# A change to a kernel

A Trainium2 kernel in Tile for eight cores. Each change is traced through the code before it is run; then its result is given, and at the end why.

## The inputs

From the reference program:

~~~python
D_MODEL = 1024
BATCH = 1
SEQ = 512
DEPTH = 1
PLE_DIM = 256
SSD_WIDTH = D_MODEL // 2
ATT_WIDTH = D_MODEL - SSD_WIDTH
MIX_WIDTH = SSD_WIDTH + ATT_WIDTH
SSD_HEAD_DIM = 64
SSD_HEADS = SSD_WIDTH // SSD_HEAD_DIM
SSD_GROUPS = 2
SSD_STATE = 128
SSD_CONV = 4
SSD_CHUNK = 128
SSD_CONV_CH = SSD_WIDTH + 2 * SSD_GROUPS * SSD_STATE
SSD_NORM_EPS = 1e-5
ATT_HEAD_DIM = 64
ATT_HEADS = ATT_WIDTH // (2 * ATT_HEAD_DIM)
Q_BLOCK = 128
SUBLN_EPS = 1e-5
OFF_Z = 0
OFF_XBC = OFF_Z + SSD_WIDTH
OFF_DT = OFF_XBC + SSD_CONV_CH
OFF_Q = OFF_DT + SSD_HEADS
OFF_K = OFF_Q + ATT_WIDTH
OFF_V = OFF_K + ATT_WIDTH
IN_PROJ = OFF_V + ATT_WIDTH
N_EXPERTS = 32
TOP_K = 4
D_EXPERT = D_MODEL
SWIGLU_LIMIT = 7.0
SWIGLU_ALPHA = 1.702
EXPERT_BLOCK = 128
NORM_EPS = 1e-6
kernel_name = 'hybrid_ssd_diffattn_moe_ple'
~~~

The reference program's inputs, by name, type and shape, before any split over the cores:

~~~text
x: bfloat16 [1, 512, 1024]
p: bfloat16 [1, 1, 512, 256]
g_mix: bfloat16 [1, 1024]
w_in: bfloat16 [1, 1024, 3080]
conv_w: bfloat16 [1, 4, 1024]
conv_b: bfloat16 [1, 1024]
dt_bias: bfloat16 [1, 8]
a_log: bfloat16 [1, 8]
d_skip: bfloat16 [1, 8]
ssd_norm_w: bfloat16 [1, 512]
lam_q1: bfloat16 [1, 64]
lam_k1: bfloat16 [1, 64]
lam_q2: bfloat16 [1, 64]
lam_k2: bfloat16 [1, 64]
subln_w: bfloat16 [1, 128]
w_out: bfloat16 [1, 1024, 1024]
g_ffn: bfloat16 [1, 1024]
w_router: bfloat16 [1, 1024, 32]
b_router: bfloat16 [1, 32]
w_up: bfloat16 [1, 32, 1024, 2048]
b_up: bfloat16 [1, 32, 2048]
w_down: bfloat16 [1, 32, 1024, 1024]
b_down: bfloat16 [1, 32, 1024]
g_ple: bfloat16 [1, 1024]
w_ple_gate: bfloat16 [1, 1024, 1024]
w_ple_proj: bfloat16 [1, 256, 1024]
g_final: bfloat16 [1024]
~~~

## The kernel

This version passes the check below.

~~~python
import numpy as np
import ml_dtypes
import concourse.bass as bass
from concourse import mybir
ALL = ("core_a", "core_b", "hbm")
F32 = mybir.dt.float32
BF = mybir.dt.bfloat16
ACT = mybir.ActivationFunctionType
OP = mybir.AluOpType
AX = mybir.AxisListType
GROUPS = [list(range(8))]
NEG = -1.0e30
def input_shard_spec():
    return {
        "p": (None, None, ALL, None),
        "w_up": (None, ALL, None, None),
        "b_up": (None, ALL, None),
        "w_down": (None, ALL, None, None),
        "dt_bias": (None, ALL),
        "a_log": (None, ALL),
        "d_skip": (None, ALL),
    }
def _consts():
    i = np.arange(128)
    ident = np.eye(128)
    tri = (i[:, None] <= i[None, :]).astype(np.float64)
    tris = (i[:, None] < i[None, :]).astype(np.float64)
    ones = np.ones((128, 128))
    neg = np.where(i[:, None] <= i[None, :], 0.0, NEG)
    iota1 = np.broadcast_to(i[None, :] + 1.0, (128, 128))
    pair = (i[:, None] % 64 == i[None, :] % 64).astype(np.float64)
    p = i % 64
    r, ii = p // 32, p % 32
    xx = np.arange(160)
    maskw = np.where(xx[None, :] <= (64 * r + ii + 32)[:, None], 0.0, NEG)
    id2 = (i[:, None] % 64 == np.arange(64)[None, :]).astype(np.float64)
    parts = dict(ident=ident, tri=tri, tris=tris, ones=ones, neg=neg, iota1=iota1, pair=pair, maskw=maskw, id2=id2)
    off, o = {}, 0
    for k, v in parts.items():
        off[k] = (o, o + v.shape[1])
        o += v.shape[1]
    return np.concatenate(list(parts.values()), axis=1).astype(ml_dtypes.bfloat16), off
def kernel(tc, ins, outs):
    nc = tc.nc
    out = outs[0]
    V, S, G, T, SY = nc.vector, nc.scalar, nc.gpsimd, nc.tensor, nc.sync
    ds = bass.ds
    ctab, coff = _consts()
    cdram = nc.inline_tensor(ctab, name="ctab")
    cpool = tc.sbuf_pool(name="cpool", bufs=1)
    C = cpool.__enter__()
    wpool = tc.sbuf_pool(name="wpool", bufs=1)
    W = wpool.__enter__()
    psp = tc.psum_pool(name="psp", bufs=1)
    PP = psp.__enter__()
    def ps(dt=F32):
        return PP.tile([128, 512 if dt == F32 else 1024], dt, name="ps", tag="ps", bufs=8)
    spid = SY.partition_id()
    ct = C.tile([128, ctab.shape[1]], BF, name="ct")
    def cc_(k):
        a, b = coff[k]
        return ct[:, a:b]
    ident = cc_("ident")
    smix = tc.sbuf_pool(name="smix", bufs=1)
    M = smix.__enter__()
    sp1 = tc.sbuf_pool(name="sp1", bufs=1)
    P1 = sp1.__enter__()
    x = ins["x"][0]
    x_sb = P1.tile([128, 4, 1024], BF, name="x_sb")
    for a in range(4):
        SY.dma_start(out=x_sb[:, a, :], in_=x[a * 128:(a + 1) * 128, :])
    S.dma_start(out=ct[:], in_=cdram[:, :])
    rows = C.tile([24, 128], BF, name="rows")
    V.memset(rows[:], 0.0)
    S.dma_start(out=rows[0:8, :], in_=ins["g_mix"][0].rearrange("(k p) -> k p", p=128))
    w_in = ins["w_in"][0].rearrange("(k p) n -> p k n", p=128)
    w_sb = P1.tile([128, 8, 769], BF, name="w_sb")
    segs = [
        (128, 256, 1024 + (spid // 4) * 128),
        (256, 384, 1280 + (spid // 4) * 128),
        (0, 64, 512 + spid * 64),
        (64, 128, spid * 64),
        (768, 769, 1536 + spid),
        (640, 768, 2568 + (spid // 2) * 128),
        (512, 640, 2056 + (spid // 2) * 128),
        (384, 512, 1544 + (spid // 2) * 128),
    ]
    with nc.allow_non_contiguous_dma(reason="column slices"):
        for lo, hi, off in segs:
            SY.dma_start(out=w_sb[:, :, lo:hi], in_=w_in[:, :, ds(off, hi - lo)])
    cw, cb = ins["conv_w"][0], ins["conv_b"][:, :]
    SY.dma_start(out=rows[8:12, :], in_=cw[:, ds(512 + (spid // 4) * 128, 128)])
    SY.dma_start(out=rows[12:13, :], in_=cb[:, ds(512 + (spid // 4) * 128, 128)])
    SY.dma_start(out=rows[13:17, :], in_=cw[:, ds(768 + (spid // 4) * 128, 128)])
    SY.dma_start(out=rows[17:18, :], in_=cb[:, ds(768 + (spid // 4) * 128, 128)])
    SY.dma_start(out=rows[18:22, 0:64], in_=cw[:, ds(spid * 64, 64)])
    SY.dma_start(out=rows[22:23, 0:64], in_=cb[:, ds(spid * 64, 64)])
    hv = C.tile([128, 3], BF, name="hv")
    for j, nm in enumerate(("dt_bias", "a_log", "d_skip")):
        S.dma_start(out=hv[:, j:j + 1], in_=ins[nm][0:1, :].partition_broadcast(128) if False else ins[nm][:, :].broadcast_to([128, 1]))
    lamr = C.tile([128, 4, 64], BF, name="lamr")
    for j, nm in enumerate(("lam_q1", "lam_k1", "lam_q2", "lam_k2")):
        S.dma_start(out=lamr[:, j, :], in_=ins[nm][:, :].broadcast_to([128, 64]))
    wu_t, wd_t = [None] * 4, [None] * 4
    def load_wu(e):
        wu_t[e] = W.tile([128, 8, 2048], BF, name="wu", tag="wu", bufs=3)
        src = ins["w_up"][0][e].rearrange("(k p) n -> p k n", p=128)
        for k in range(0, 8, 2):
            SY.dma_start(out=wu_t[e][:, k:k + 2, :], in_=src[:, k:k + 2, :])
    def load_wd(e):
        wd_t[e] = W.tile([128, 8, 1024], BF, name="wd", tag="wd", bufs=2)
        src = ins["w_down"][0][e].rearrange("(k p) n -> p k n", p=128)
        for k in range(0, 8, 4):
            SY.dma_start(out=wd_t[e][:, k:k + 4, :], in_=src[:, k:k + 4, :])
    load_wu(0)
    load_wd(0)
    load_wu(1)
    rows2 = C.tile([40, 256], BF, name="rows2")
    V.memset(rows2[:], 0.0)
    S.dma_start(out=rows2[0:32, :], in_=ins["b_up"][0].rearrange("e (m x) -> (e m) x", x=256))
    rows3 = C.tile([32, 128], BF, name="rows3")
    V.memset(rows3[:], 0.0)
    S.dma_start(out=rows3[0:8, :], in_=ins["g_ple"][0].rearrange("(k p) -> k p", p=128))
    S.dma_start(out=rows3[8:16, :], in_=ins["g_ffn"][0].rearrange("(k p) -> k p", p=128))
    S.dma_start(out=rows3[16:17, :], in_=ins["subln_w"][:, :])
    S.dma_start(out=rows3[17:25, 0:64], in_=ins["ssd_norm_w"][0].rearrange("(k p) -> k p", p=64))
    gf_b = C.tile([128, 512], BF, name="gf_b")
    x_own = C.tile([128, 512], BF, name="x_own")
    gfin2 = ins["g_final"].rearrange("(o d) -> o d", o=1)
    for h in range(2):
        hs = slice(64 * h, 64 * h + 64)
        fs = slice(512 * h, 512 * h + 512)
        S.dma_start(out=gf_b[hs, :], in_=ins["g_ffn"][:, fs].broadcast_to([64, 512]))
        SY.dma_start(out=x_own[hs, :], in_=x[ds(spid * 64, 64), fs])
    wr = C.tile([128, 8, 32], BF, name="wr")
    S.dma_start(out=wr[:], in_=ins["w_router"][0].rearrange("(k p) n -> p k n", p=128))
    br_b = C.tile([64, 32], BF, name="br_b")
    S.dma_start(out=br_b[:], in_=ins["b_router"][:, :].broadcast_to([64, 32]))
    nhalf = C.tile([128, 8], F32, name="nhalf")
    V.memset(nhalf[:], -0.5)
    trif = C.tile([128, 128], F32, name="trif")
    G.tensor_copy(trif[:], cc_("tri"))
    pairf = C.tile([128, 128], F32, name="pairf")
    G.tensor_copy(pairf[:], cc_("pair"))
    def rstd(dst, src, n, eps, parts, cols):
        tmp = M2.tile([128, 8], F32, name="rstd_tmp", tag="rstd_tmp", bufs=2)
        V.tensor_scalar(tmp[0:parts, 0:cols], src, 1.0 / n, eps, OP.mult, OP.add)
        G.tensor_tensor(out=dst, in0=tmp[0:parts, 0:cols], in1=nhalf[0:parts, 0:cols], op=OP.pow)
    M2 = C
    rT = C.tile([128, 24], F32, name="rT")
    pt = ps(BF)
    T.transpose(pt[:, 0:24], rows[:], ident[0:24, 0:24])
    V.tensor_copy(rT[:], pt[:, 0:24])
    cwh = C.tile([128, 15], F32, name="cwh")
    V.tensor_scalar_mul(cwh[:], rT[:, 8:23], 0.5)
    r3T = C.tile([128, 32], F32, name="r3T")
    pt = ps(BF)
    T.transpose(pt[:, 0:32], rows3[:], ident[0:32, 0:32])
    V.tensor_copy(r3T[:], pt[:, 0:32])
    bupT = C.tile([128, 2, 32], F32, name="bupT")
    pt = ps(BF)
    r2v = rows2[:].rearrange("r (p i) -> r i p", i=2)
    for i in range(2):
        T.transpose(pt[:, i * 32:i * 32 + 32], r2v[0:32, i, :], ident[0:32, 0:32])
    V.tensor_copy(bupT[:].rearrange("p i c -> p (i c)"), pt[:, 0:64])
    ss = C.tile([128, 4], F32, name="ss")
    rr = C.tile([128, 4], F32, name="rr")
    xT = P1.tile([128, 8, 512], BF, name="xT")
    tps = [ps(BF) for _ in range(4)]
    for a in range(4):
        junk = M.tile([128, 1024], BF, name="junk", tag="junk", bufs=1)
        if a % 2 == 0:
            S.activation(junk[:], x_sb[:, a, :], ACT.Square, accum_out=ss[:, a:a + 1])
        else:
            V.scalar_tensor_tensor(out=junk[:], in0=x_sb[:, a, :], scalar=1.0, in1=x_sb[:, a, :], op0=OP.mult, op1=OP.mult, accum_out=ss[:, a:a + 1])
        rstd(rr[:, a:a + 1], ss[:, a:a + 1], 1024, 1e-6, 128, 1)
        V.tensor_scalar_mul(x_sb[:, a, :], x_sb[:, a, :], rr[:, a:a + 1])
        for k in range(8):
            o = (k % 2) * 512 + a * 128
            T.transpose(tps[k // 2][:, o:o + 128], x_sb[:, a, k * 128:(k + 1) * 128], ident)
    for k in range(8):
        src = tps[k // 2][:, (k % 2) * 512:(k % 2) * 512 + 512]
        if k % 2 == 0:
            V.tensor_scalar_mul(xT[:, k, :], src, rT[:, k:k + 1])
        else:
            S.activation(xT[:, k, :], src, ACT.Copy, scale=rT[:, k:k + 1])
    def proj(lo, hi):
        p_ = ps()
        for k in range(8):
            T.matmul(p_[0:hi - lo, :], w_sb[:, k, lo:hi], xT[:, k, :], start=(k == 0), stop=(k == 7))
        return p_
    def conv(p_, parts, c0, nm):
        acc = M.tile([128, 512], F32, name="acc_" + nm, tag="cacc", bufs=2)
        th = M.tile([128, 512], F32, name="th_" + nm, tag="cth", bufs=2)
        o = M.tile([parts, 512], BF, name="cv_" + nm)
        S.activation(acc[0:parts, :], p_[0:parts, :], ACT.Identity, scale=cwh[0:parts, c0 + 3:c0 + 4], bias=cwh[0:parts, c0 + 4:c0 + 5])
        for s in (1, 2, 3):
            V.scalar_tensor_tensor(out=acc[0:parts, s:512], in0=p_[0:parts, 0:512 - s], scalar=cwh[0:parts, c0 + 3 - s:c0 + 4 - s], in1=acc[0:parts, s:512], op0=OP.mult, op1=OP.add)
        S.activation(th[0:parts, :], acc[0:parts, :], ACT.Tanh)
        V.scalar_tensor_tensor(out=o[:], in0=th[0:parts, :], scalar=1.0, in1=acc[0:parts, :], op0=OP.add, op1=OP.mult)
        return o
    vps = [ps(), ps()]
    for a in range(4):
        o_ = vps[a // 2][:, (a % 2) * 129:(a % 2) * 129 + 129]
        for k in range(8):
            T.matmul(o_, xT[:, k, a * 128:(a + 1) * 128], w_sb[:, k, 640:769], start=(k == 0), stop=(k == 7))
    v_sb = M.tile([128, 4, 128], BF, name="v_sb")
    dtr = M.tile([128, 4], F32, name="dtr")
    for i in range(2):
        pv = vps[i][:, 0:258].rearrange("p (a n) -> p a n", n=129)
        V.tensor_scalar(dtr[:, 2 * i:2 * i + 2], pv[:, :, 128], hv[:, 0:1], None, OP.add)
        S.copy(v_sb[:, 2 * i:2 * i + 2, :], pv[:, :, 0:128])
    nabs = M.tile([128, 4], F32, name="nabs")
    V.scalar_tensor_tensor(out=nabs[:], in0=dtr[:], scalar=-1.0, in1=dtr[:], op0=OP.mult, op1=OP.min)
    e1 = M.tile([128, 4], F32, name="e1")
    S.activation(e1[:], nabs[:], ACT.Exp)
    al = M.tile([128, 1], F32, name="al")
    S.activation(al[:], hv[:, 1:2], ACT.Exp)
    l1 = M.tile([128, 4], F32, name="l1")
    S.activation(l1[:], e1[:], ACT.Ln, bias=1.0)
    dt = M.tile([128, 4], F32, name="dt")
    V.scalar_tensor_tensor(out=dt[:], in0=dtr[:], scalar=0.0, in1=l1[:], op0=OP.max, op1=OP.add)
    adt = M.tile([128, 4], F32, name="adt")
    V.tensor_scalar(adt[:], dt[:], al[:], -1.0, OP.mult, OP.mult)
    pB = proj(128, 256)
    pC = proj(256, 384)
    pX = proj(0, 128)
    BT = conv(pB, 128, 0, "B")
    CT = conv(pC, 128, 5, "C")
    XTc = conv(pX, 64, 10, "X")
    thz_ = M.tile([128, 512], F32, name="thz", tag="cth", bufs=2)
    thz = thz_[0:64, :]
    S.activation(thz, pX[64:128, :], ACT.Tanh, scale=0.5)
    zc_ = M.tile([128, 512], F32, name="zc", tag="cacc", bufs=2)
    zc = zc_[0:64, :]
    S.copy(zc, pX[64:128, :])
    sz2 = M.tile([64, 512], F32, name="sz2")
    G.tensor_scalar(sz2[:], thz, 1.0, None, OP.add)
    G.tensor_tensor(out=sz2[:], in0=sz2[:], in1=zc, op=OP.mult)
    pa = ps()
    T.matmul(pa[:, 0:4], trif[:], adt[:], start=True, stop=True)
    nacum = M.tile([128, 4], F32, name="nacum")
    V.tensor_scalar_mul(nacum[:], pa[:, 0:4], -1.0)
    adtB = M.tile([128, 4, 128], F32, name="adtB")
    V.tensor_copy(adtB[:], adt[:].unsqueeze(2).to_broadcast([128, 4, 128]))
    pAb = ps()
    for c in range(4):
        T.matmul(pAb[:, c * 128:(c + 1) * 128], adtB[:, c, :], trif[:], start=(c == 0), stop=True, skip_group_check=True)
    eA = M.tile([128, 512], BF, name="eA")
    S.activation(eA[:], pAb[:], ACT.Exp)
    dec = M.tile([128, 4], F32, name="dec")
    alast = M.tile([128, 4], F32, name="alast")
    V.tensor_copy(alast[:], pAb[:].rearrange("p (c l) -> p c l", l=128)[:, :, 127])
    V.tensor_add(dec[:], alast[:], nacum[:])
    S.activation(dec[:], dec[:], ACT.Exp)
    dl = M.tile([128, 4], F32, name="dl")
    S.activation(dl[:], alast[:], ACT.Exp)
    for c in range(4):
        T.matmul(pAb[:, c * 128:(c + 1) * 128], ident, cc_("neg"), start=False, stop=True, skip_group_check=True)
    LT = M.tile([128, 512], BF, name="LT")
    for c in range(4):
        S.activation(LT[:, c * 128:(c + 1) * 128], pAb[:, c * 128:(c + 1) * 128], ACT.Exp, bias=nacum[:, c:c + 1])
    pCB = ps()
    for c in range(4):
        cs = slice(c * 128, (c + 1) * 128)
        T.matmul(pCB[:, cs], BT[:, cs], CT[:, cs], start=True, stop=True)
    MT = M.tile([128, 512], BF, name="MT")
    V.tensor_tensor(out=MT[:], in0=pCB[:], in1=LT[:], op=OP.mult)
    CP = M.tile([128, 512], BF, name="CP")
    V.tensor_tensor(out=CP[:], in0=CT[:], in1=eA[:], op=OP.mult)
    pXT = ps(BF)
    for c in range(4):
        T.transpose(pXT[:, c * 64:(c + 1) * 64], XTc[:, c * 128:(c + 1) * 128], ident[0:64, 0:64])
    Xd = M.tile([128, 4, 64], BF, name="Xd")
    V.tensor_tensor(out=Xd[:], in0=pXT[:, 0:256].rearrange("p (c n) -> p c n", n=64), in1=dt[:].unsqueeze(2).to_broadcast([128, 4, 64]), op=OP.mult)
    Xe = M.tile([128, 4, 64], BF, name="Xe")
    V.tensor_tensor(out=Xe[:], in0=Xd[:], in1=dec[:].unsqueeze(2).to_broadcast([128, 4, 64]), op=OP.mult)
    pBT = ps(BF)
    for c in range(3):
        T.transpose(pBT[:, c * 128:(c + 1) * 128], BT[:, c * 128:(c + 1) * 128], ident)
    Bk = M.tile([128, 384], BF, name="Bk")
    S.copy(Bk[:], pBT[:, 0:384])
    pS = ps()
    for c in range(3):
        T.matmul(pS[:, c * 64:(c + 1) * 64], Bk[:, c * 128:(c + 1) * 128], Xe[:, c, :], start=True, stop=True)
    Hs = M.tile([128, 3, 64], F32, name="Hs")
    Hb = M.tile([128, 3, 64], BF, name="Hb")
    V.tensor_copy(Hs[:, 0, :], pS[:, 0:64])
    for c in (1, 2):
        V.scalar_tensor_tensor(out=Hs[:, c, :], in0=Hs[:, c - 1, :], scalar=dl[:, c:c + 1], in1=pS[:, c * 64:(c + 1) * 64], op0=OP.mult, op1=OP.add)
    V.tensor_copy(Hb[:], Hs[:])
    Dd = M.tile([64, 64], BF, name="Dd")
    V.tensor_scalar(Dd[:], ident[0:64, 0:64], hv[0:64, 2:3], None, OP.mult)
    pY = ps()
    T.matmul(pY[0:64, :], Dd[:], XTc[:], start=True, stop=False, skip_group_check=True)
    for c in range(4):
        cs = slice(c * 128, (c + 1) * 128)
        T.matmul(pY[0:64, cs], Xd[:, c, :], MT[:, cs], start=False, stop=(c == 0), skip_group_check=True)
        if c:
            T.matmul(pY[0:64, cs], Hb[:, c - 1, :], CP[:, cs], start=False, stop=True, skip_group_check=True)
    ysrc = M.tile([64, 512], BF, name="ysrc")
    V.scalar_tensor_tensor(out=ysrc[:], in0=pY[0:64, :], scalar=0.5, in1=sz2[:], op0=OP.mult, op1=OP.mult)
    qd = T.partition_id()
    dvid = V.partition_id()
    msk = M.tile([128, 128], BF, name="msk")
    mw = cc_("maskw")
    V.tensor_copy(msk[:], mw[:, ds(32 - (dvid % 2) * 32, 128)])
    lam2 = M.tile([128, 2, 64], F32, name="lam2")
    V.tensor_tensor(out=lam2[:], in0=lamr[:, 0:4:2, :], in1=lamr[:, 1:4:2, :], op=OP.mult)
    lams = M.tile([128, 2], F32, name="lams")
    V.reduce_sum(lams[:], lam2[:], axis=AX.X)
    S.activation(lams[:], lams[:], ACT.Exp)
    coef = M.tile([128, 1], F32, name="coef")
    V.memset(coef[:], 1.0)
    V.scalar_tensor_tensor(out=coef[64:128, :], in0=lams[64:128, 1:2], scalar=-0.2, in1=lams[64:128, 0:1], op0=OP.add, op1=OP.subtract)
    pK = proj(512, 640)
    kT = M.tile([128, 512], BF, name="kT")
    V.tensor_copy(kT[:], pK[:])
    pQ = ps()
    qoff = (qd % 2) * 32
    for k in range(8):
        xr = xT[:, k, :].rearrange("p (r t) -> p r t", t=64)
        T.matmul(pQ[:, 0:256], w_sb[:, k, 384:512], xr[:, :, ds(qoff, 32)], start=(k == 0), stop=(k == 7))
    qbd = M.tile([128, 4, 2, 64], BF, name="qbd")
    G.memset(qbd[:], 0.0)
    for j in range(2):
        js = slice(64 * j, 64 * j + 64)
        V.tensor_copy(qbd[js, :, j, :], pQ[js, 0:256].rearrange("p (b q) -> p b q", q=64))
    sp1.__exit__(None, None, None)
    sp2 = tc.sbuf_pool(name="sp2", bufs=1, reuse_waits="tile")
    P2 = sp2.__enter__()
    sden = M.tile([128, 4], F32, name="sden")
    nmax = M.tile([128, 4], F32, name="nmax")
    A_t = []
    for b in range(4):
        ext = (b + 1) * 128
        pS_ = ps()
        T.matmul(pS_[:, 0:ext], qbd[:, b, :, :].rearrange("p j q -> p (j q)"), kT[:, 0:ext], start=True, stop=False, skip_group_check=True)
        T.matmul(pS_[:, b * 128:ext], ident, msk[:], start=False, stop=True, skip_group_check=True)
        V.reduce_max(nmax[:, b:b + 1], pS_[:, 0:ext], axis=AX.X)
        V.tensor_scalar_mul(nmax[:, b:b + 1], nmax[:, b:b + 1], -0.125)
        A_b = M.tile([128, ext], BF, name=f"A{b}")
        S.activation(A_b[:, 0:ext], pS_[:, 0:ext], ACT.Exp, scale=0.125, bias=nmax[:, b:b + 1], accum_out=sden[:, b:b + 1])
        A_t.append(A_b)
    rden = M.tile([128, 4], F32, name="rden")
    V.reciprocal(rden[:], sden[:])
    V.tensor_scalar(rden[:], rden[:], coef[:], None, OP.mult)
    pW = [ps(), ps()]
    WT = M.tile([128, 10, 64], BF, name="WT")
    idx = 0
    for b in range(4):
        Db = M.tile([128, 64], BF, name="Db", tag="Db", bufs=4)
        V.tensor_scalar(Db[:], cc_("id2"), rden[:, b:b + 1], None, OP.mult)
        for kt in range(b + 1):
            o_ = pW[0][:, idx * 64:idx * 64 + 64] if idx < 6 else pW[1][:, (idx - 6) * 64:(idx - 6) * 64 + 64]
            T.matmul(o_, A_t[b][:, kt * 128:(kt + 1) * 128], Db[:], start=True, stop=True)
            idx += 1
    V.tensor_copy(WT[:, 0:6, :].rearrange("p a q -> p (a q)"), pW[0][:, 0:384])
    S.copy(WT[:, 6:10, :].rearrange("p a q -> p (a q)"), pW[1][:, 0:256])
    pO = ps()
    idx = 0
    for b in range(4):
        o_ = pO[(b % 2) * 64:(b % 2) * 64 + 64, (b // 2) * 128:(b // 2) * 128 + 128]
        for kt in range(b + 1):
            T.matmul(o_, WT[:, idx, :], v_sb[:, kt, :], start=(kt == 0), stop=(kt == b))
            idx += 1
    oss = M.tile([128, 2], F32, name="oss")
    orr = M.tile([128, 2], F32, name="orr")
    o_sb = M.tile([128, 256], BF, name="o_sb")
    V.tensor_copy(o_sb[:], pO[:, 0:256])
    for i in range(2):
        jk = M.tile([128, 128], BF, name="jk", tag="jk", bufs=2)
        S.activation(jk[:], pO[:, i * 128:(i + 1) * 128], ACT.Square, accum_out=oss[:, i:i + 1])
    rstd(orr[:], oss[:], 128, 1e-5, 128, 2)
    pOT = ps()
    for i in range(2):
        D2 = M.tile([128, 128], BF, name="D2", tag="D2", bufs=2)
        V.tensor_scalar(D2[:], ident, orr[:, i:i + 1], None, OP.mult)
        T.matmul(pOT[:, i * 128:(i + 1) * 128], o_sb[:, i * 128:(i + 1) * 128], D2[:], start=True, stop=True)
    osrc = M.tile([128, 256], BF, name="osrc")
    S.copy(osrc[:], pOT[:, 0:256])
    def exchange(dst, src, n=1, **kw):
        with tc.collective(replica_groups=GROUPS, shared_outs=[dst], sems=1) as cc:
            (recv,) = cc.sems
            inc = cc.remote_dma_broadcast_einops(dst, src, remote_sem=recv, **kw)
            cc.wait_inc(recv, inc, acquire=[dst])
    y_r = C.tile([64, 8, 64], BF, name="y_r")
    o_r = C.tile([128, 8, 32], BF, name="o_r")
    exchange(y_r[:], ysrc[:].rearrange("p (s t) -> p s t", t=64), rearrange="R p S t -> S p R t")
    exchange(o_r[:], osrc[:].rearrange("p (s t) -> p s t", t=32), rearrange="R p S t -> S p R t")
    wos = P2.tile([64, 8, 1024], BF, name="wos")
    woa = P2.tile([128, 4, 1024], BF, name="woa")
    wo = ins["w_out"][0]
    SY.dma_start(out=wos[:], in_=wo[0:512, :].rearrange("(h p) n -> p h n", p=64))
    SY.dma_start(out=woa[:], in_=wo[512:1024, :].rearrange("(h p) n -> p h n", p=128))
    for h in range(8):
        G.tensor_scalar(wos[:, h, :], wos[:, h, :], r3T[0:64, 17 + h:18 + h], 1.0, OP.mult, OP.mult)
    for h in range(4):
        G.tensor_scalar(woa[:, h, :], woa[:, h, :], r3T[:, 16:17], 0.8, OP.mult, OP.mult)
    wrg = C.tile([128, 8, 32], BF, name="wrg")
    for k in range(8):
        G.tensor_scalar(wrg[:, k, :], wr[:, k, :], r3T[:, 8 + k:9 + k], 1.0, OP.mult, OP.mult)
    load_wd(1)
    load_wu(2)
    sq = P2.tile([64, 8, 64], BF, name="sq")
    S.activation(sq[:], y_r[:], ACT.Square)
    pst = ps()
    for g in range(2):
        for h in range(2):
            for j in range(4):
                T.matmul(pst[64 * h:64 * h + 64, g:g + 1], sq[:, 4 * g + j, :], cc_("ones")[0:64, 0:1], start=(j == 0), stop=(j == 3))
    rg = C.tile([128, 2], F32, name="rg")
    rstd(rg[:], pst[:, 0:2], 256, 1e-5, 128, 2)
    pG = [ps(), ps(), ps()]
    for g in range(2):
        for j in range(4):
            for h in range(2):
                T.matmul(pG[g][64 * h:64 * h + 64, :], y_r[:, 4 * g + j, :], wos[:, 4 * g + j, h * 512:(h + 1) * 512], start=(j == 0), stop=(j == 3))
    for j in range(4):
        for h in range(2):
            T.matmul(pG[2][64 * h:64 * h + 64, :], o_r[:, 2 * j:2 * j + 2, :].rearrange("p a t -> p (a t)"), woa[:, j, h * 512:(h + 1) * 512], start=(j == 0), stop=(j == 3))
    x1 = C.tile([128, 512], F32, name="x1")
    V.tensor_tensor(out=x1[:], in0=pG[2][:], in1=x_own[:], op=OP.add)
    for g in range(2):
        V.scalar_tensor_tensor(out=x1[:], in0=pG[g][:], scalar=rg[:, g:g + 1], in1=x1[:], op0=OP.mult, op1=OP.add)
    sp2.__exit__(None, None, None)
    smix.__exit__(None, None, None)
    spe = tc.sbuf_pool(name="spe", bufs=1, reuse_waits="tile")
    E = spe.__enter__()
    M2 = C
    def row_rstd(src, nm):
        jk = E.tile([128, 512], BF, name="jkr", tag="jkr", bufs=1)
        s1 = E.tile([128, 1], F32, name="s1", tag="s1", bufs=2)
        S.activation(jk[:], src, ACT.Square, accum_out=s1[:])
        p_ = ps()
        T.matmul(p_[:, 0:1], pairf[:], s1[:], start=True, stop=True)
        r_ = E.tile([128, 1], F32, name="r_" + nm)
        rstd(r_[:], p_[:, 0:1], 1024, 1e-6, 128, 1)
        return r_
    def transpose_own(src, nm):
        xb = E.tile([128, 512], BF, name="xb_" + nm, tag="xbo", bufs=1)
        S.copy(xb[:], src)
        p_ = ps(BF)
        for kk in range(4):
            T.transpose(p_[:, kk * 128:(kk + 1) * 128], xb[:, kk * 128:(kk + 1) * 128], ident)
        o = E.tile([128, 4, 2, 64], BF, name="xt_" + nm, tag="xto", bufs=1)
        V.tensor_copy(o[:].rearrange("p a b c -> p (a b c)"), p_[:, 0:512])
        return o
    x1T = transpose_own(x1[:], "1")
    r1 = row_rstd(x1[:], "1")
    t_own = E.tile([128, 512], BF, name="t_own")
    V.scalar_tensor_tensor(out=t_own[:], in0=x1[:], scalar=r1[:], in1=gf_b[:], op0=OP.mult, op1=OP.mult)
    t_all = E.tile([128, 8, 512], BF, name="t_all", tag="big8", bufs=2)
    exchange(t_all[:], t_own[:], repeat="R (h p) f -> S (R p) h f", sizes=dict(h=8))
    pl = ps()
    for k in range(8):
        h, kk = k // 4, k % 4
        T.matmul(pl[0:64, 0:32], x1T[:, kk, h, :], wrg[:, k, :], start=(k == 0), stop=(k == 7))
    lg = E.tile([64, 32], F32, name="lg")
    V.scalar_tensor_tensor(out=lg[:], in0=pl[0:64, 0:32], scalar=r1[0:64, :], in1=br_b[:], op0=OP.mult, op1=OP.add)
    m8 = E.tile([64, 8], F32, name="m8")
    V.max(m8[:], lg[:])
    nm0 = E.tile([64, 1], F32, name="nm0")
    V.tensor_scalar_mul(nm0[:], m8[:, 0:1], -1.0)
    V.memset(m8[:, 4:8], -3.0e38)
    lr = E.tile([64, 32], F32, name="lr")
    V.match_replace(out=lr[:], in_to_replace=m8[:], in_values=lg[:], imm_value=-3.0e38)
    ex = E.tile([64, 32], F32, name="ex")
    S.activation(ex[:], lg[:], ACT.Exp, bias=nm0[:])
    mk = E.tile([64, 32], F32, name="mk")
    V.tensor_tensor(out=mk[:], in0=lr[:], in1=lg[:], op=OP.not_equal)
    gs = E.tile([64, 1], F32, name="gs")
    V.scalar_tensor_tensor(out=ex[:], in0=ex[:], scalar=1.0, in1=mk[:], op0=OP.mult, op1=OP.mult, accum_out=gs[:])
    V.reciprocal(gs[:], gs[:])
    gate = E.tile([64, 32], F32, name="gate")
    V.tensor_scalar(gate[:], ex[:], gs[:], None, OP.mult)
    g_t = E.tile([128, 4, 4], F32, name="g_t")
    exchange(g_t[:], gate[:].rearrange("t (s e) -> t s e", e=4), rearrange="R (a p) S e -> S (R p) a e", sizes=dict(a=4))
    mask = E.tile([128, 4, 4], BF, name="mask")
    V.tensor_scalar(mask[:], g_t[:], 0.0, None, OP.is_gt)
    pp_ = ps()
    mf = mask[:].rearrange("p a e -> p (a e)")
    T.matmul(pp_[:, 0:16], cc_("tris"), mf, start=True, stop=False, skip_group_check=True)
    for s in (1, 2, 3):
        T.matmul(pp_[:, 4 * s:16], cc_("ones"), mf[:, 0:16 - 4 * s], start=False, stop=(s == 3), skip_group_check=True)
    pos = E.tile([128, 4, 4], BF, name="pos")
    V.scalar_tensor_tensor(out=pos[:].rearrange("p a e -> p (a e)"), in0=pp_[:, 0:16], scalar=1.0, in1=mf, op0=OP.add, op1=OP.mult)
    gh = E.tile([128, 4, 4], BF, name="gh")
    V.tensor_scalar(gh[:], g_t[:], 0.5, None, OP.mult)
    Pm, GT = [], []
    for e in range(4):
        Pe = E.tile([128, 4, 128], BF, name=f"P{e}")
        V.tensor_tensor(out=Pe[:], in0=cc_("iota1").unsqueeze(1).to_broadcast([128, 4, 128]), in1=pos[:, :, e:e + 1].to_broadcast([128, 4, 128]), op=OP.is_equal)
        Pm.append(Pe)
    y_all = E.tile([128, 4, 1024], BF, name="y_all")
    for e in range(4):
        if e == 1:
            load_wd(2)
            load_wu(3)
        if e == 2:
            load_wd(3)
        px = [ps(), ps()]
        for kd in range(8):
            h, kk = kd // 4, kd % 4
            for a in range(4):
                T.matmul(px[h][:, kk * 128:(kk + 1) * 128], t_all[:, h * 4 + a, kk * 128:(kk + 1) * 128], Pm[e][:, a, :], start=(a == 0), stop=(a == 3))
        xs = E.tile([128, 8, 128], BF, name="xs", tag="xs", bufs=2)
        S.copy(xs[:, 0:4, :].rearrange("p a q -> p (a q)"), px[0][:])
        V.tensor_copy(xs[:, 4:8, :].rearrange("p a q -> p (a q)"), px[1][:])
        Ge = E.tile([128, 4, 128], BF, name="Ge", tag="Ge", bufs=2)
        G.tensor_tensor(out=Ge[:], in0=Pm[e][:], in1=gh[:, :, e:e + 1].to_broadcast([128, 4, 128]), op=OP.mult)
        pgt = ps(BF)
        for a in range(4):
            T.transpose(pgt[:, a * 128:(a + 1) * 128], Ge[:, a, :], ident)
        GTe = E.tile([128, 512], BF, name=f"GT{e}")
        S.copy(GTe[:], pgt[:, 0:512])
        GT.append(GTe)
        act = E.tile([128, 8, 128], BF, name="act", tag="act", bufs=2)
        for hf in range(2):
            pgu = [ps(), ps()]
            for mm in range(4):
                m = hf * 4 + mm
                for i in range(2):
                    for k in range(8):
                        T.matmul(pgu[i][:, mm * 128:(mm + 1) * 128], wu_t[e][:, k, m * 256 + i:(m + 1) * 256:2], xs[:, k, :], start=(k == 0), stop=(k == 7))
            gu = []
            for i in range(2):
                t_ = E.tile([128, 4, 128], BF, name=f"gu{i}", tag=f"gu{i}", bufs=2)
                c0 = e * 8 + hf * 4
                V.tensor_tensor(out=t_[:], in0=pgu[i][:].rearrange("p (m q) -> p m q", q=128), in1=bupT[:, i, c0:c0 + 4].unsqueeze(2).to_broadcast([128, 4, 128]), op=OP.add)
                gu.append(t_)
            V.tensor_scalar(gu[0][:], gu[0][:], 7.0, None, OP.min)
            V.tensor_scalar(gu[1][:], gu[1][:], 7.0, -7.0, OP.min, OP.max)
            th = E.tile([128, 4, 128], BF, name="thm", tag="thm", bufs=2)
            S.activation(th[:], gu[0][:], ACT.Tanh, scale=0.851)
            V.scalar_tensor_tensor(out=gu[0][:], in0=th[:], scalar=1.0, in1=gu[0][:], op0=OP.add, op1=OP.mult)
            V.scalar_tensor_tensor(out=act[:, hf * 4:hf * 4 + 4, :], in0=gu[1][:], scalar=1.0, in1=gu[0][:], op0=OP.add, op1=OP.mult)
        py = [ps(), ps()]
        for f in range(8):
            for h in range(2):
                T.matmul(py[h][:], act[:, f, :], wd_t[e][:, f, h * 512:(h + 1) * 512], start=(f == 0), stop=(f == 7))
        S.copy(y_all[:, e, 0:512], py[0][:])
        V.tensor_copy(y_all[:, e, 512:1024], py[1][:])
    wgp = W.tile([128, 11, 1024], BF, name="wgp", tag="wu", bufs=3)
    wg = wgp[:, 0:8, :]
    wp = wgp[:, 8:10, :]
    bd_sb = wgp[0:32, 10, :]
    SY.dma_start(out=wg, in_=ins["w_ple_gate"][0].rearrange("(k p) n -> p k n", p=128))
    SY.dma_start(out=wp, in_=ins["w_ple_proj"][0].rearrange("(k p) n -> p k n", p=128))
    SY.dma_start(out=bd_sb, in_=ins["b_down"][0])
    gfin_b = E.tile([128, 512], BF, name="gfin_b")
    for h in range(2):
        SY.dma_start(out=gfin_b[64 * h:64 * h + 64, :], in_=gfin2[:, 512 * h:512 * h + 512].broadcast_to([64, 512]))
    p_sb = E.tile([64, 256], BF, name="p_sb")
    SY.dma_start(out=p_sb[:], in_=ins["p"][0, 0])
    for k in range(8):
        G.tensor_scalar(wg[:, k, :], wg[:, k, :], r3T[:, k:k + 1], 1.0, OP.mult, OP.mult)
    ppT = ps(BF)
    for k in range(2):
        T.transpose(ppT[:, k * 64:(k + 1) * 64], p_sb[:, k * 128:(k + 1) * 128], ident[0:64, 0:64])
    pTs = E.tile([128, 128], BF, name="pTs")
    S.copy(pTs[:], ppT[:, 0:128])
    ppp = ps()
    for k in range(2):
        for h in range(2):
            T.matmul(ppp[64 * h:64 * h + 64, :], pTs[:, k * 64:(k + 1) * 64], wp[:, k, h * 512:(h + 1) * 512], start=(k == 0), stop=(k == 1))
    pph = E.tile([128, 512], F32, name="pph")
    S.mul(pph[:], ppp[:], 0.5)
    gb = E.tile([64, 32], BF, name="gb")
    V.tensor_copy(gb[:], gate[:])
    pgb = ps(BF)
    T.transpose(pgb[0:32, 0:64], gb[:], ident[0:64, 0:64])
    gTb = E.tile([32, 64], BF, name="gTb")
    V.tensor_copy(gTb[:], pgb[0:32, 0:64])
    pbd = ps()
    for h in range(2):
        T.matmul(pbd[64 * h:64 * h + 64, :], gTb[:], bd_sb[:, h * 512:(h + 1) * 512], start=True, stop=True)
    x1b = E.tile([128, 512], F32, name="x1b")
    V.tensor_tensor(out=x1b[:], in0=pbd[:], in1=x1[:], op=OP.add)
    acc = E.tile([128, 8, 512], BF, name="acc", tag="big8", bufs=2)
    rc = E.tile([128, 8, 512], BF, name="rc", tag="big8", bufs=2)
    for h in range(2):
        for a in range(4):
            pc = ps()
            for e in range(4):
                T.matmul(pc[:], GT[e][:, a * 128:(a + 1) * 128], y_all[:, e, h * 512:(h + 1) * 512], start=(e == 0), stop=(e == 3))
            if a % 2 == 0:
                S.copy(acc[:, h * 4 + a, :], pc[:])
            else:
                V.tensor_copy(acc[:, h * 4 + a, :], pc[:])
    exchange(rc[:], acc[:], rearrange="R (S p) h f -> S (h p) R f")
    pm = ps()
    for r in range(8):
        T.matmul(pm[:], ident, rc[:, r, :], start=(r == 0), stop=(r == 7))
    x2 = E.tile([128, 512], F32, name="x2")
    V.tensor_tensor(out=x2[:], in0=pm[:], in1=x1b[:], op=OP.add)
    x2T = transpose_own(x2[:], "2")
    r2 = row_rstd(x2[:], "2")
    V.tensor_scalar_mul(r2[:], r2[:], 0.5)
    pgt2 = ps()
    for k in range(8):
        h0, kk = k // 4, k % 4
        for h in range(2):
            T.matmul(pgt2[64 * h:64 * h + 64, :], x2T[:, kk, h0, :], wg[:, k, h * 512:(h + 1) * 512], start=(k == 0), stop=(k == 7))
    sg = E.tile([128, 512], F32, name="sg")
    S.activation(sg[:], pgt2[:], ACT.Tanh, scale=r2[:])
    V.scalar_tensor_tensor(out=sg[:], in0=sg[:], scalar=1.0, in1=pph[:], op0=OP.add, op1=OP.mult)
    V.tensor_add(x2[:], x2[:], sg[:])
    r4 = row_rstd(x2[:], "3")
    o_own = E.tile([128, 512], BF, name="o_own")
    V.scalar_tensor_tensor(out=o_own[:], in0=x2[:], scalar=r4[:], in1=gfin_b[:], op0=OP.mult, op1=OP.mult)
    o_all = E.tile([128, 8, 512], BF, name="o_all", tag="big8", bufs=2)
    exchange(o_all[:], o_own[:], repeat="R p f -> S p R f")
    ov = out[0].rearrange("(r t) n -> t r n", t=64)
    for h in range(2):
        SY.dma_start(out=ov[:, :, h * 512:(h + 1) * 512], in_=o_all[64 * h:64 * h + 64, :, :])
    spe.__exit__(None, None, None)
    psp.__exit__(None, None, None)
    wpool.__exit__(None, None, None)
    cpool.__exit__(None, None, None)
~~~

## The check

Each version is built for the chip and then run in the instruction-level simulator with its race detector on. The run must end, and the outputs must be finite and agree with the reference within bounds. A version can fail by a data race, a semaphore race, a deadlock, NaN or inf, wrong values, a read of memory that it has not written, or a refusal by the build. The simulator fills memory that was never written with NaN and refuses most reads of bytes that still belong to an earlier tile. Tile gives a tile its slot at its first write; tiles of one tag take their slots in the order in which the code first writes them, while other ready work may be reordered; a deadlock over slots is found when the kernel is built. The race detector takes semaphore waits and drains, with what follows from them, as order. Queue order serves between TensorE's matmuls and transposes, except in the row-tile case below; on another engine it does not order a compute instruction's write after an earlier compute instruction's read, whatever the distance. It also counts as data races, when nothing orders them, two engines on one PSUM bank and 32-partition quadrant, reads included; two matmuls from different row tiles of one tiling mode into one bank and quadrant; and two Pool instructions in which different Q7 cores both read or both write the same 16 partitions, the cores being counted from each operand's start partition. A wait on an engine's compute instruction covers its earlier compute instructions. Most reads of SBUF or PSUM bytes last written under another tensor's name are refused, padding included.

## Change 1, to the kernel above

~~~diff
--- before.py
+++ after.py
@@ -5,6 +5,7 @@
 ALL = ("core_a", "core_b", "hbm")
 F32 = mybir.dt.float32
 BF = mybir.dt.bfloat16
+HF = mybir.dt.float16
 ACT = mybir.ActivationFunctionType
 OP = mybir.AluOpType
 AX = mybir.AxisListType
@@ -61,6 +62,8 @@
         a, b = coff[k]
         return ct[:, a:b]
     ident = cc_("ident")
+    identh = C.tile([128, 128], HF, name="identh")
+    V.tensor_copy(identh[:], ident)
     smix = tc.sbuf_pool(name="smix", bufs=1)
     M = smix.__enter__()
     sp1 = tc.sbuf_pool(name="sp1", bufs=1)
@@ -108,7 +111,7 @@
         for k in range(0, 8, 2):
             SY.dma_start(out=wu_t[e][:, k:k + 2, :], in_=src[:, k:k + 2, :])
     def load_wd(e):
-        wd_t[e] = W.tile([128, 8, 1024], BF, name="wd", tag="wd", bufs=2)
+        wd_t[e] = W.tile([128, 8, 1024], BF, name="wd", tag="wd", bufs=1)
         src = ins["w_down"][0][e].rearrange("(k p) n -> p k n", p=128)
         for k in range(0, 8, 4):
             SY.dma_start(out=wd_t[e][:, k:k + 4, :], in_=src[:, k:k + 4, :])
@@ -165,8 +168,9 @@
     V.tensor_copy(bupT[:].rearrange("p i c -> p (i c)"), pt[:, 0:64])
     ss = C.tile([128, 4], F32, name="ss")
     rr = C.tile([128, 4], F32, name="rr")
-    xT = P1.tile([128, 8, 512], BF, name="xT")
-    tps = [ps(BF) for _ in range(4)]
+    xT = P1.tile([128, 8, 512], HF, name="xT")
+    xn = P1.tile([128, 4, 1024], HF, name="xn")
+    tps = [ps(HF) for _ in range(4)]
     for a in range(4):
         junk = M.tile([128, 1024], BF, name="junk", tag="junk", bufs=1)
         if a % 2 == 0:
@@ -174,10 +178,10 @@
         else:
             V.scalar_tensor_tensor(out=junk[:], in0=x_sb[:, a, :], scalar=1.0, in1=x_sb[:, a, :], op0=OP.mult, op1=OP.mult, accum_out=ss[:, a:a + 1])
         rstd(rr[:, a:a + 1], ss[:, a:a + 1], 1024, 1e-6, 128, 1)
-        V.tensor_scalar_mul(x_sb[:, a, :], x_sb[:, a, :], rr[:, a:a + 1])
+        V.tensor_scalar_mul(xn[:, a, :], x_sb[:, a, :], rr[:, a:a + 1])
         for k in range(8):
             o = (k % 2) * 512 + a * 128
-            T.transpose(tps[k // 2][:, o:o + 128], x_sb[:, a, k * 128:(k + 1) * 128], ident)
+            T.transpose(tps[k // 2][:, o:o + 128], xn[:, a, k * 128:(k + 1) * 128], identh[:])
     for k in range(8):
         src = tps[k // 2][:, (k % 2) * 512:(k % 2) * 512 + 512]
         if k % 2 == 0:
@@ -192,7 +196,7 @@
     def conv(p_, parts, c0, nm):
         acc = M.tile([128, 512], F32, name="acc_" + nm, tag="cacc", bufs=2)
         th = M.tile([128, 512], F32, name="th_" + nm, tag="cth", bufs=2)
-        o = M.tile([parts, 512], BF, name="cv_" + nm)
+        o = M.tile([parts, 512], HF, name="cv_" + nm)
         S.activation(acc[0:parts, :], p_[0:parts, :], ACT.Identity, scale=cwh[0:parts, c0 + 3:c0 + 4], bias=cwh[0:parts, c0 + 4:c0 + 5])
         for s in (1, 2, 3):
             V.scalar_tensor_tensor(out=acc[0:parts, s:512], in0=p_[0:parts, 0:512 - s], scalar=cwh[0:parts, c0 + 3 - s:c0 + 4 - s], in1=acc[0:parts, s:512], op0=OP.mult, op1=OP.add)
@@ -204,7 +208,7 @@
         o_ = vps[a // 2][:, (a % 2) * 129:(a % 2) * 129 + 129]
         for k in range(8):
             T.matmul(o_, xT[:, k, a * 128:(a + 1) * 128], w_sb[:, k, 640:769], start=(k == 0), stop=(k == 7))
-    v_sb = M.tile([128, 4, 128], BF, name="v_sb")
+    v_sb = M.tile([128, 4, 128], HF, name="v_sb")
     dtr = M.tile([128, 4], F32, name="dtr")
     for i in range(2):
         pv = vps[i][:, 0:258].rearrange("p (a n) -> p a n", n=129)
@@ -246,7 +250,7 @@
     pAb = ps()
     for c in range(4):
         T.matmul(pAb[:, c * 128:(c + 1) * 128], adtB[:, c, :], trif[:], start=(c == 0), stop=True, skip_group_check=True)
-    eA = M.tile([128, 512], BF, name="eA")
+    eA = M.tile([128, 512], HF, name="eA")
     S.activation(eA[:], pAb[:], ACT.Exp)
     dec = M.tile([128, 4], F32, name="dec")
     alast = M.tile([128, 4], F32, name="alast")
@@ -257,39 +261,39 @@
     S.activation(dl[:], alast[:], ACT.Exp)
     for c in range(4):
         T.matmul(pAb[:, c * 128:(c + 1) * 128], ident, cc_("neg"), start=False, stop=True, skip_group_check=True)
-    LT = M.tile([128, 512], BF, name="LT")
+    LT = M.tile([128, 512], HF, name="LT")
     for c in range(4):
         S.activation(LT[:, c * 128:(c + 1) * 128], pAb[:, c * 128:(c + 1) * 128], ACT.Exp, bias=nacum[:, c:c + 1])
     pCB = ps()
     for c in range(4):
         cs = slice(c * 128, (c + 1) * 128)
         T.matmul(pCB[:, cs], BT[:, cs], CT[:, cs], start=True, stop=True)
-    MT = M.tile([128, 512], BF, name="MT")
+    MT = M.tile([128, 512], HF, name="MT")
     V.tensor_tensor(out=MT[:], in0=pCB[:], in1=LT[:], op=OP.mult)
-    CP = M.tile([128, 512], BF, name="CP")
+    CP = M.tile([128, 512], HF, name="CP")
     V.tensor_tensor(out=CP[:], in0=CT[:], in1=eA[:], op=OP.mult)
-    pXT = ps(BF)
+    pXT = ps(HF)
     for c in range(4):
-        T.transpose(pXT[:, c * 64:(c + 1) * 64], XTc[:, c * 128:(c + 1) * 128], ident[0:64, 0:64])
-    Xd = M.tile([128, 4, 64], BF, name="Xd")
+        T.transpose(pXT[:, c * 64:(c + 1) * 64], XTc[:, c * 128:(c + 1) * 128], identh[0:64, 0:64])
+    Xd = M.tile([128, 4, 64], HF, name="Xd")
     V.tensor_tensor(out=Xd[:], in0=pXT[:, 0:256].rearrange("p (c n) -> p c n", n=64), in1=dt[:].unsqueeze(2).to_broadcast([128, 4, 64]), op=OP.mult)
-    Xe = M.tile([128, 4, 64], BF, name="Xe")
+    Xe = M.tile([128, 4, 64], HF, name="Xe")
     V.tensor_tensor(out=Xe[:], in0=Xd[:], in1=dec[:].unsqueeze(2).to_broadcast([128, 4, 64]), op=OP.mult)
-    pBT = ps(BF)
+    pBT = ps(HF)
     for c in range(3):
-        T.transpose(pBT[:, c * 128:(c + 1) * 128], BT[:, c * 128:(c + 1) * 128], ident)
-    Bk = M.tile([128, 384], BF, name="Bk")
+        T.transpose(pBT[:, c * 128:(c + 1) * 128], BT[:, c * 128:(c + 1) * 128], identh[:])
+    Bk = M.tile([128, 384], HF, name="Bk")
     S.copy(Bk[:], pBT[:, 0:384])
     pS = ps()
     for c in range(3):
         T.matmul(pS[:, c * 64:(c + 1) * 64], Bk[:, c * 128:(c + 1) * 128], Xe[:, c, :], start=True, stop=True)
     Hs = M.tile([128, 3, 64], F32, name="Hs")
-    Hb = M.tile([128, 3, 64], BF, name="Hb")
+    Hb = M.tile([128, 3, 64], HF, name="Hb")
     V.tensor_copy(Hs[:, 0, :], pS[:, 0:64])
     for c in (1, 2):
         V.scalar_tensor_tensor(out=Hs[:, c, :], in0=Hs[:, c - 1, :], scalar=dl[:, c:c + 1], in1=pS[:, c * 64:(c + 1) * 64], op0=OP.mult, op1=OP.add)
     V.tensor_copy(Hb[:], Hs[:])
-    Dd = M.tile([64, 64], BF, name="Dd")
+    Dd = M.tile([64, 64], HF, name="Dd")
     V.tensor_scalar(Dd[:], ident[0:64, 0:64], hv[0:64, 2:3], None, OP.mult)
     pY = ps()
     T.matmul(pY[0:64, :], Dd[:], XTc[:], start=True, stop=False, skip_group_check=True)
@@ -298,7 +302,7 @@
         T.matmul(pY[0:64, cs], Xd[:, c, :], MT[:, cs], start=False, stop=(c == 0), skip_group_check=True)
         if c:
             T.matmul(pY[0:64, cs], Hb[:, c - 1, :], CP[:, cs], start=False, stop=True, skip_group_check=True)
-    ysrc = M.tile([64, 512], BF, name="ysrc")
+    ysrc = M.tile([64, 512], HF, name="ysrc")
     V.scalar_tensor_tensor(out=ysrc[:], in0=pY[0:64, :], scalar=0.5, in1=sz2[:], op0=OP.mult, op1=OP.mult)
     qd = T.partition_id()
     dvid = V.partition_id()
@@ -314,14 +318,14 @@
     V.memset(coef[:], 1.0)
     V.scalar_tensor_tensor(out=coef[64:128, :], in0=lams[64:128, 1:2], scalar=-0.2, in1=lams[64:128, 0:1], op0=OP.add, op1=OP.subtract)
     pK = proj(512, 640)
-    kT = M.tile([128, 512], BF, name="kT")
+    kT = M.tile([128, 512], HF, name="kT")
     V.tensor_copy(kT[:], pK[:])
     pQ = ps()
     qoff = (qd % 2) * 32
     for k in range(8):
         xr = xT[:, k, :].rearrange("p (r t) -> p r t", t=64)
         T.matmul(pQ[:, 0:256], w_sb[:, k, 384:512], xr[:, :, ds(qoff, 32)], start=(k == 0), stop=(k == 7))
-    qbd = M.tile([128, 4, 2, 64], BF, name="qbd")
+    qbd = M.tile([128, 4, 2, 64], HF, name="qbd")
     G.memset(qbd[:], 0.0)
     for j in range(2):
         js = slice(64 * j, 64 * j + 64)
@@ -339,17 +343,17 @@
         T.matmul(pS_[:, b * 128:ext], ident, msk[:], start=False, stop=True, skip_group_check=True)
         V.reduce_max(nmax[:, b:b + 1], pS_[:, 0:ext], axis=AX.X)
         V.tensor_scalar_mul(nmax[:, b:b + 1], nmax[:, b:b + 1], -0.125)
-        A_b = M.tile([128, ext], BF, name=f"A{b}")
+        A_b = M.tile([128, ext], HF, name=f"A{b}")
         S.activation(A_b[:, 0:ext], pS_[:, 0:ext], ACT.Exp, scale=0.125, bias=nmax[:, b:b + 1], accum_out=sden[:, b:b + 1])
         A_t.append(A_b)
     rden = M.tile([128, 4], F32, name="rden")
     V.reciprocal(rden[:], sden[:])
     V.tensor_scalar(rden[:], rden[:], coef[:], None, OP.mult)
     pW = [ps(), ps()]
-    WT = M.tile([128, 10, 64], BF, name="WT")
+    WT = M.tile([128, 10, 64], HF, name="WT")
     idx = 0
     for b in range(4):
-        Db = M.tile([128, 64], BF, name="Db", tag="Db", bufs=4)
+        Db = M.tile([128, 64], HF, name="Db", tag="Db", bufs=4)
         V.tensor_scalar(Db[:], cc_("id2"), rden[:, b:b + 1], None, OP.mult)
         for kt in range(b + 1):
             o_ = pW[0][:, idx * 64:idx * 64 + 64] if idx < 6 else pW[1][:, (idx - 6) * 64:(idx - 6) * 64 + 64]
@@ -366,7 +370,7 @@
             idx += 1
     oss = M.tile([128, 2], F32, name="oss")
     orr = M.tile([128, 2], F32, name="orr")
-    o_sb = M.tile([128, 256], BF, name="o_sb")
+    o_sb = M.tile([128, 256], HF, name="o_sb")
     V.tensor_copy(o_sb[:], pO[:, 0:256])
     for i in range(2):
         jk = M.tile([128, 128], BF, name="jk", tag="jk", bufs=2)
@@ -374,18 +378,18 @@
     rstd(orr[:], oss[:], 128, 1e-5, 128, 2)
     pOT = ps()
     for i in range(2):
-        D2 = M.tile([128, 128], BF, name="D2", tag="D2", bufs=2)
+        D2 = M.tile([128, 128], HF, name="D2", tag="D2", bufs=2)
         V.tensor_scalar(D2[:], ident, orr[:, i:i + 1], None, OP.mult)
         T.matmul(pOT[:, i * 128:(i + 1) * 128], o_sb[:, i * 128:(i + 1) * 128], D2[:], start=True, stop=True)
-    osrc = M.tile([128, 256], BF, name="osrc")
+    osrc = M.tile([128, 256], HF, name="osrc")
     S.copy(osrc[:], pOT[:, 0:256])
     def exchange(dst, src, n=1, **kw):
         with tc.collective(replica_groups=GROUPS, shared_outs=[dst], sems=1) as cc:
             (recv,) = cc.sems
             inc = cc.remote_dma_broadcast_einops(dst, src, remote_sem=recv, **kw)
             cc.wait_inc(recv, inc, acquire=[dst])
-    y_r = C.tile([64, 8, 64], BF, name="y_r")
-    o_r = C.tile([128, 8, 32], BF, name="o_r")
+    y_r = C.tile([64, 8, 64], HF, name="y_r")
+    o_r = C.tile([128, 8, 32], HF, name="o_r")
     exchange(y_r[:], ysrc[:].rearrange("p (s t) -> p s t", t=64), rearrange="R p S t -> S p R t")
     exchange(o_r[:], osrc[:].rearrange("p (s t) -> p s t", t=32), rearrange="R p S t -> S p R t")
     wos = P2.tile([64, 8, 1024], BF, name="wos")
@@ -393,11 +397,12 @@
     wo = ins["w_out"][0]
     SY.dma_start(out=wos[:], in_=wo[0:512, :].rearrange("(h p) n -> p h n", p=64))
     SY.dma_start(out=woa[:], in_=wo[512:1024, :].rearrange("(h p) n -> p h n", p=128))
+    wosh, woah = wos[:].bitcast(HF), woa[:].bitcast(HF)
     for h in range(8):
-        G.tensor_scalar(wos[:, h, :], wos[:, h, :], r3T[0:64, 17 + h:18 + h], 1.0, OP.mult, OP.mult)
+        G.tensor_scalar(wosh[:, h, :], wos[:, h, :], r3T[0:64, 17 + h:18 + h], 1.0, OP.mult, OP.mult)
     for h in range(4):
-        G.tensor_scalar(woa[:, h, :], woa[:, h, :], r3T[:, 16:17], 0.8, OP.mult, OP.mult)
-    wrg = C.tile([128, 8, 32], BF, name="wrg")
+        G.tensor_scalar(woah[:, h, :], woa[:, h, :], r3T[:, 16:17], 0.8, OP.mult, OP.mult)
+    wrg = C.tile([128, 8, 32], HF, name="wrg")
     for k in range(8):
         G.tensor_scalar(wrg[:, k, :], wr[:, k, :], r3T[:, 8 + k:9 + k], 1.0, OP.mult, OP.mult)
     load_wd(1)
@@ -415,10 +420,10 @@
     for g in range(2):
         for j in range(4):
             for h in range(2):
-                T.matmul(pG[g][64 * h:64 * h + 64, :], y_r[:, 4 * g + j, :], wos[:, 4 * g + j, h * 512:(h + 1) * 512], start=(j == 0), stop=(j == 3))
+                T.matmul(pG[g][64 * h:64 * h + 64, :], y_r[:, 4 * g + j, :], wosh[:, 4 * g + j, h * 512:(h + 1) * 512], start=(j == 0), stop=(j == 3))
     for j in range(4):
         for h in range(2):
-            T.matmul(pG[2][64 * h:64 * h + 64, :], o_r[:, 2 * j:2 * j + 2, :].rearrange("p a t -> p (a t)"), woa[:, j, h * 512:(h + 1) * 512], start=(j == 0), stop=(j == 3))
+            T.matmul(pG[2][64 * h:64 * h + 64, :], o_r[:, 2 * j:2 * j + 2, :].rearrange("p a t -> p (a t)"), woah[:, j, h * 512:(h + 1) * 512], start=(j == 0), stop=(j == 3))
     x1 = C.tile([128, 512], F32, name="x1")
     V.tensor_tensor(out=x1[:], in0=pG[2][:], in1=x_own[:], op=OP.add)
     for g in range(2):
@@ -438,12 +443,12 @@
         rstd(r_[:], p_[:, 0:1], 1024, 1e-6, 128, 1)
         return r_
     def transpose_own(src, nm):
-        xb = E.tile([128, 512], BF, name="xb_" + nm, tag="xbo", bufs=1)
+        xb = E.tile([128, 512], HF, name="xb_" + nm, tag="xbo", bufs=1)
         S.copy(xb[:], src)
-        p_ = ps(BF)
+        p_ = ps(HF)
         for kk in range(4):
-            T.transpose(p_[:, kk * 128:(kk + 1) * 128], xb[:, kk * 128:(kk + 1) * 128], ident)
-        o = E.tile([128, 4, 2, 64], BF, name="xt_" + nm, tag="xto", bufs=1)
+            T.transpose(p_[:, kk * 128:(kk + 1) * 128], xb[:, kk * 128:(kk + 1) * 128], identh[:])
+        o = E.tile([128, 4, 2, 64], HF, name="xt_" + nm, tag="xto", bufs=1)
         V.tensor_copy(o[:].rearrange("p a b c -> p (a b c)"), p_[:, 0:512])
         return o
     x1T = transpose_own(x1[:], "1")
~~~

### Trace

Step 1. The hunks in order.
- `HF = mybir.dt.float16` is a name only.
- After `ident = cc_("ident")`: new tile `identh` in `C`, [128,128] fp16, 256 B per partition, and `V.tensor_copy(identh[:], ident)`, which reads columns of `ct`.
- Tag `wd` goes from `bufs=2` to `bufs=1`.
- `xT` becomes fp16; new `xn` [128,4,1024] fp16 in `P1`; `tps` becomes `ps(HF)`. The normalised x goes to `xn` instead of back into `x_sb`; the transposes read `xn` and `identh`.
- Conv outputs, `v_sb`, `eA`, `LT`, `MT`, `CP`, `pXT`, `Xd`, `Xe`, `pBT`, `Bk`, `Hb`, `Dd`, `ysrc` become fp16.
- `kT`, `qbd`, `A_b`, `WT`, `Db`, `o_sb`, `D2`, `osrc`, `y_r`, `o_r` become fp16.
- `wosh`, `woah` are fp16 bitcasts of `wos`, `woa`, written by Pool; the `pG` matmuls read them. `wrg` becomes fp16.
- `transpose_own` uses fp16 tiles, fp16 PSUM and `identh`.

Step 2. The new read: who writes `ct` before it? The tile is made by `ct = C.tile([128, ctab.shape[1]], BF, name="ct")`, which writes nothing. `cc_` only slices, so `ident` is `ct[:, 0:128]`. In the printed order the next instruction is the added `V.tensor_copy(identh[:], ident)`. After it come the `smix` and `sp1` pools and four loads of `x_sb`, and only then
`S.dma_start(out=ct[:], in_=cdram[:, :])`.
That DMA is the sole writer of `ct` in the whole kernel. The copy therefore stands before the first write in trace order.

Step 3. Could the scheduler place the DMA ahead of the copy? Dependencies come from the access history as instructions are traced. At the copy the history of `ct` is empty, so there is no read-after-write edge to the DMA. The later DMA is a write after an earlier read, and that edge holds the DMA behind the copy. Reordering of ready work cannot invert it. The old users, among them `trif` from `cc_("tri")`, `pairf` and the `rows` transpose, all sit below the DMA; `identh` is the only use above it.

Step 4. What does the copy see? A tile has its slot at its first write, and `ct` has no write at that point. No earlier tile of that name supplies bytes. Either the read is refused because the tile holds nothing yet, or it reaches bytes that nobody wrote, which the simulator fills with NaN. Both come from one fact: a read of memory that was never written. If the value did travel on, `identh` would be NaN and each `T.transpose(tps[k // 2][...], xn[...], identh[:])` would take it as its identity, but that is later than the read itself.

Step 5. `wd` with one slot: does a cycle arise? `load_wd(0)` takes the slot. `load_wd(1)`, written after the `wos` loads, must wait until the `py` matmuls of e=0 have read `wd_t[0]`. On the SY queue `load_wu(2)` may stand behind it. What does e=0 need? `wu_t[0]` and `wd_t[0]`, loaded at the start, plus `t_all` and the gates, which come from exchanges. No printed SY load behind `load_wd(1)` feeds e=0. At e=1, `load_wd(2)` waits for e=1's `py`, and `load_wu(3)` waits for `wu` slot 0, released by e=0. e=1 needs `wu_t[1]` and `wd_t[1]`, both ahead. At e=2, `load_wd(3)` waits for e=2, which needs `wu_t[2]` and `wd_t[2]`, also ahead. e=3 needs `wu_t[3]`, queued behind `load_wd(2)`, which e=1 releases. The chain advances at every trip; it costs overlap only. The queue that carries the exchanges is not printed.

Step 6. Space: `wd` gives back 8·1024·2 = 16384 B per partition. `xn` takes 4·1024·2 = 8192 B and `identh` 256 B. The other changes keep two bytes per element. The total falls.

Step 7. PSUM and operand types. `ps(HF)` gives 1024 elements of 2 B, which is one 2 KiB bank, as with bf16. Each fp16 transpose has fp16 data, `identh` and fp16 output, so input and output types agree. Pair rule for 2-byte transposes: offsets `o` are multiples of 128, widths are 128 or 64, so runs are even and 4-byte aligned. Mixed matmuls such as fp16 `xT` with bf16 `w_sb` keep both operands at 16 bits; the Trainium skill does not say that such a pair is refused. `adtB` with `trif` stays fp32 on both sides.

Step 8. Does fp16 range break anything? `eA`, `LT`, `A_b` are exponentials of nonpositive values, at most about 1. The -1e30 constants remain in the bf16 `ct`, added in fp32 PSUM. `xn` is RMS-normalised, of magnitude up to at most 32. `Db` holds `rden`, at most of order `coef`. No overflow follows from the printed lines.

Step 9. In-place bitcast: `G.tensor_scalar(wosh[:, h, :], wos[:, h, :], ...)` writes two bytes where it read two, at the same address and partition, so each Q7 core touches its own partitions. The matmuls read `wosh`, a view of the same tile `wos`, so the bytes lie under that name and the Pool writes precede them. The exchanges carry `ysrc`/`y_r` and `osrc`/`o_r`, fp16 on both ends, with no cast.

Step 10. Weighing. The type change, the single `wd` slot and the bitcast show no fault. The copy into `identh` precedes the only write of `ct`, on every schedule, and it is met at the start of the program. The forecast is a refused read of unwritten memory; a refusal while building, or NaN on the way, are the neighbouring forms of that fault.

Verdict before the run: it reads memory that it has not written, or goes out of bounds (chance of passing: 3 in 100).

### Result

The version read memory that it had not written, or went out of bounds.

~~~text
concourse.bass_interp.WorkerFailure: Worker process crashed during simulation: 1 (exit code 1), 2 (exit code 1), 3 (exit code 1), 7 (exit code 1), 8 (exit code 1)
Worker 1 raised RuntimeError: Attempt to read data for sbuf tensor ct_105 (id: 6) accessed memory that's uninitialized
(The other workers' errors are in this exception's `raised`, and on stderr.)
~~~

## Trying a fix

Step 2 found this fault: `ct_105` in the message is the tile `ct`, which `V.tensor_copy(identh[:], ident)` reads before its only write, `S.dma_start(out=ct[:], in_=cdram[:, :])`. A repair must place the copy after that load and before the first transpose with `identh`; directly below the load does both.

~~~diff
--- before.py
+++ after.py
@@ -64,5 +64,4 @@
     ident = cc_("ident")
     identh = C.tile([128, 128], HF, name="identh")
-    V.tensor_copy(identh[:], ident)
     smix = tc.sbuf_pool(name="smix", bufs=1)
     M = smix.__enter__()
@@ -74,4 +73,5 @@
         SY.dma_start(out=x_sb[:, a, :], in_=x[a * 128:(a + 1) * 128, :])
     S.dma_start(out=ct[:], in_=cdram[:, :])
+    V.tensor_copy(identh[:], ident)
     rows = C.tile([24, 128], BF, name="rows")
     V.memset(rows[:], 0.0)
~~~

With the copy below the load, it has a read-after-write edge on the DMA, so `identh` holds the identity before any transpose reads it. No tile or byte is added. The remaining risk is a second fault hidden behind the early stop: the single `wd` slot, the `wosh` and `woah` bitcasts, or mixed fp16 and bf16 matmul operands. The trace found none of these wrong, so a pass is likely. Chance of passing: 85 in 100.

The patched version passed the check.

The run confirms that the moved copy ends the refused read and that no second fault in the rest of change 1 stops the check; the patched version was not run on a chip. It cures the fault: the copy takes the wait on the load that it needs, and no part of the change is given up. The printed code shows no other place with this slip. The hunks passed together, so none is proven alone.

## Why change 1 failed

Tile draws its dependencies from a tile's access history as the instructions are traced. Of the writes to the tile, a read waits only for those traced before it; a write traced later is ordered behind the read. Before the change each use of `ct`, the first being those for `trif` and `pairf`, stood below the load.

A chip would be harmed, though that is not run: the copy would take whatever bytes lay in SBUF, and `identh` feeds the transposes that make `xT`.

The trace in hindsight. The forecast was right. Steps 2 and 3 decided it and hold. Step 4 left open a refusal for lack of a slot or a NaN; the result settles that the build went through and the simulator refused the read.

Step 5 left open the queue that carries the exchanges; the patched version keeps the single `wd` slot and passes, so that doubt is settled for the build and the simulator.

To carry over. When a change adds or moves a read of a tile, find the instruction that fills the bytes it reads and check that the read is written below it, because Tile orders a read after a write only if it has already traced that write. A tile sliced under another name, as `ident` is from `ct`, counts as the tile itself.
